# Prompt attention: transpose fills may also use the idle upper halves of the two wide score tiles in PSUM

A Trainium2 kernel in raw Bass, reviewed for correctness before it was run.

## The reference

~~~python
import jax, jax.numpy as jnp
from jax import lax
import numpy as np
D_MODEL = 1024
BATCH = 1
SEQ = 1024
DEPTH = 1
DEC_BATCH = 8
DEC_SEQ = 4
PAST_LEN = 256
PAGE_SIZE = 128
HEAD_DIM = 64
N_HEADS = D_MODEL // HEAD_DIM
H_A = N_HEADS // 2
H_B = N_HEADS - H_A
KVH_B = 2
GROUP_B = H_B // KVH_B
IDX_HEADS = 8
IDX_DIM = 64
PATTERNS = ((128, 1), (512, 4), (2048, 16))
MAX_WINDOW = 2048
BAND = 128
TOPK_MAX = 256
QBLOCK = 128
ROPE_THETA = 500000.0
ROPE_DIM = HEAD_DIM // 4
D_FF = -(-8 * D_MODEL // (3 * 256)) * 256
EPS = 1e-6
PROJ_SIZES = (H_A * HEAD_DIM, H_A * HEAD_DIM, H_A * HEAD_DIM,
              H_B * HEAD_DIM, KVH_B * HEAD_DIM, KVH_B * HEAD_DIM,
              IDX_HEADS * IDX_DIM, IDX_DIM, IDX_HEADS)
PROJ_WIDTH = sum(PROJ_SIZES)
kernel_name = "hybrid_dilated_dsa_decoder_step"
def rms_norm(x, g):
    xf = x.astype(jnp.float32)
    y = xf * lax.rsqrt(jnp.mean(xf * xf, axis=-1, keepdims=True) + EPS)
    return (y * g.astype(jnp.float32)).astype(x.dtype)
def rope(x, pos):
    half = ROPE_DIM // 2
    inv = ROPE_THETA ** (-jnp.arange(half, dtype=jnp.float32) / half)
    ang = pos.astype(jnp.float32)[:, None] * inv[None, :]
    cos = jnp.cos(ang)[:, None, :]
    sin = jnp.sin(ang)[:, None, :]
    xr = x[..., :ROPE_DIM].astype(jnp.float32)
    x1, x2 = xr[..., :half], xr[..., half:]
    rot = jnp.concatenate([x1 * cos - x2 * sin, x1 * sin + x2 * cos], axis=-1).astype(x.dtype)
    return jnp.concatenate([rot, x[..., ROPE_DIM:]], axis=-1)
def split_proj(h):
    parts, start = [], 0
    for size in PROJ_SIZES:
        parts.append(h[..., start:start + size])
        start += size
    return parts
def layer_front(x, c, pos, w_ada, b_ada, norm1_g, w_in, q_norm_a, k_norm_a, q_norm_b, k_norm_b):
    N, S, _ = x.shape
    mod = jax.nn.silu(c) @ w_ada + b_ada
    sh1, sc1, g1, sh2, sc2, g2 = jnp.split(mod[:, None, :], 6, axis=-1)
    xn = rms_norm(x, norm1_g) * (1 + sc1) + sh1
    qa, ka, va, qb, kb, vb, iq, ik, iw = split_proj(xn @ w_in)
    qa = rope(rms_norm(qa.reshape(N, S, H_A, HEAD_DIM), q_norm_a), pos)
    ka = rope(rms_norm(ka.reshape(N, S, H_A, HEAD_DIM), k_norm_a), pos)
    va = va.reshape(N, S, H_A, HEAD_DIM)
    qb = rope(rms_norm(qb.reshape(N, S, H_B, HEAD_DIM), q_norm_b), pos)
    kb = rope(rms_norm(kb.reshape(N, S, KVH_B, HEAD_DIM), k_norm_b), pos)
    vb = vb.reshape(N, S, KVH_B, HEAD_DIM)
    iq = rope(iq.reshape(N, S, IDX_HEADS, IDX_DIM), pos)
    ik = rope(ik.reshape(N, S, 1, IDX_DIM), pos)[:, :, 0]
    iw = iw * IDX_HEADS ** -0.5
    return (qa, ka, va, qb, kb, vb, iq, ik, iw), (g1, sh2, sc2, g2)
def layer_back(x, oa, ob, mods, w_out, norm2_g, w_gate_up, w_down):
    g1, sh2, sc2, g2 = mods
    N, S, _ = x.shape
    o = jnp.concatenate([oa.reshape(N, S, -1), ob.reshape(N, S, -1)], axis=-1).astype(x.dtype)
    x = x + g1 * (o @ w_out)
    xn = rms_norm(x, norm2_g) * (1 + sc2) + sh2
    gate, up = jnp.split(xn @ w_gate_up, 2, axis=-1)
    return x + g2 * ((jax.nn.silu(gate) * up) @ w_down)
def dilated_prompt(q, k, v, window, dil):
    N, S, H, Dh = q.shape
    reach = window // dil
    Ls = S // dil
    nb = -(-Ls // BAND)
    Lp = nb * BAND
    def strided(t):
        t = t.reshape(N, Ls, dil, H, Dh).transpose(0, 2, 1, 3, 4)
        t = jnp.pad(t, ((0, 0), (0, 0), (0, Lp - Ls), (0, 0), (0, 0)))
        return t.reshape(N, dil, nb, BAND, H, Dh)
    def with_prev(t):
        prev = jnp.pad(t, ((0, 0), (0, 0), (1, 0), (0, 0), (0, 0), (0, 0)))[:, :, :-1]
        return jnp.concatenate([prev, t], axis=3)
    qs = strided(q)
    kk, vv = with_prev(strided(k)), with_prev(strided(v))
    s = jnp.einsum('nrbqhd,nrbkhd->nrbhqk', qs, kk, preferred_element_type=jnp.float32) * HEAD_DIM ** -0.5
    qi = jnp.arange(BAND)[:, None] + BAND
    ki = jnp.arange(2 * BAND)[None, :]
    dist = qi - ki
    key_idx = jnp.arange(nb)[:, None, None] * BAND - BAND + ki[None]
    valid = ((dist >= 0) & (dist <= reach))[None] & (key_idx >= 0)
    s = jnp.where(valid[None, None, :, None], s, -jnp.inf)
    m = jnp.max(s, axis=-1, keepdims=True)
    p = jnp.exp(s - m)
    l = jnp.sum(p, axis=-1, keepdims=True)
    o = jnp.einsum('nrbhqk,nrbkhd->nrbqhd', p / l, vv.astype(jnp.float32))
    lse = (m + jnp.log(l))[..., 0].transpose(0, 1, 2, 4, 3)
    o = o.reshape(N, dil, Lp, H, Dh)[:, :, :Ls].transpose(0, 2, 1, 3, 4).reshape(N, S, H, Dh)
    lse = lse.reshape(N, dil, Lp, H)[:, :, :Ls].transpose(0, 2, 1, 3).reshape(N, S, H)
    return o, lse
def dilated_sample(q, k_all, v_all, buf_len, window, dil):
    N, T, H, Dh = q.shape
    reach = window // dil
    idx = buf_len + jnp.arange(T)[:, None] - dil * jnp.arange(reach + 1)[None, :]
    valid = idx >= 0
    idx = jnp.maximum(idx, 0)
    kg, vg = k_all[:, idx], v_all[:, idx]
    s = jnp.einsum('nthd,ntkhd->nthk', q, kg, preferred_element_type=jnp.float32) * HEAD_DIM ** -0.5
    s = jnp.where(valid[None, :, None, :], s, -jnp.inf)
    m = jnp.max(s, axis=-1, keepdims=True)
    p = jnp.exp(s - m)
    l = jnp.sum(p, axis=-1, keepdims=True)
    o = jnp.einsum('nthk,ntkhd->nthd', p / l, vg.astype(jnp.float32))
    return o, (m + jnp.log(l))[..., 0]
def combine_patterns(outs, lses):
    w = jax.nn.softmax(jnp.stack(lses, axis=0), axis=0)
    return jnp.sum(w[..., None] * jnp.stack(outs, axis=0), axis=0)
def indexer_scores(iq, iw, ik):
    dots = jnp.einsum('nqhd,nld->nqhl', iq, ik, preferred_element_type=jnp.float32) * IDX_DIM ** -0.5
    return jnp.einsum('nqh,nqhl->nql', iw.astype(jnp.float32), jax.nn.relu(dots))
def select_keys(scores, qpos, topk):
    L = scores.shape[-1]
    causal = jnp.arange(L)[None, :] <= qpos[:, None]
    scores = jnp.where(causal[None], scores, -jnp.inf)
    _, sel = lax.top_k(scores, topk)
    return sel, sel <= qpos[None, :, None]
def gathered_attention(q, kg, vg, ok):
    N, Q = q.shape[:2]
    qg = q.reshape(N, Q, KVH_B, GROUP_B, HEAD_DIM)
    s = jnp.einsum('nqkgd,nqtkd->nqkgt', qg, kg, preferred_element_type=jnp.float32) * HEAD_DIM ** -0.5
    s = jnp.where(ok[:, :, None, None, :], s, -jnp.inf)
    p = jax.nn.softmax(s, axis=-1)
    o = jnp.einsum('nqkgt,nqtkd->nqkgd', p, vg.astype(jnp.float32))
    return o.reshape(N, Q, H_B, HEAD_DIM)
def sparse_prompt(qb, kb, vb, iq, ik, iw):
    N, S = qb.shape[:2]
    topk = min(TOPK_MAX, S // 4)
    bidx = jnp.arange(N)[:, None, None]
    def block(start):
        sl = lambda t: lax.dynamic_slice_in_dim(t, start, QBLOCK, axis=1)
        qpos = start + jnp.arange(QBLOCK)
        sel, ok = select_keys(indexer_scores(sl(iq), sl(iw), ik), qpos, topk)
        return gathered_attention(sl(qb), kb[bidx, sel], vb[bidx, sel], ok)
    out = lax.map(block, jnp.arange(0, S, QBLOCK))
    return jnp.moveaxis(out, 0, 1).reshape(N, S, H_B, HEAD_DIM)
def sparse_sample(qb, kb, vb, iq, ik, iw, cache_k, cache_v, cache_idx_k, page_table):
    N, T = qb.shape[:2]
    past = page_table.shape[1] * PAGE_SIZE
    topk = min(TOPK_MAX, (past + T) // 4)
    ik_all = jnp.concatenate([cache_idx_k[page_table].reshape(N, past, IDX_DIM), ik], axis=1)
    qpos = past + jnp.arange(T)
    sel, ok = select_keys(indexer_scores(iq, iw, ik_all), qpos, topk)
    bidx = jnp.arange(N)[:, None, None]
    in_past = (sel < past)[..., None, None]
    ps = jnp.minimum(sel, past - 1)
    phys = page_table[bidx, ps // PAGE_SIZE]
    off = ps % PAGE_SIZE
    ns = jnp.clip(sel - past, 0, T - 1)
    kg = jnp.where(in_past, cache_k[phys, off], kb[bidx, ns])
    vg = jnp.where(in_past, cache_v[phys, off], vb[bidx, ns])
    return gathered_attention(qb, kg, vg, ok)
def setup_inputs(seed: int = 0) -> dict:
    key = jax.random.key(seed)
    ks = jax.random.split(key, 24)
    f32 = jnp.float32
    n_pages = PAST_LEN // PAGE_SIZE
    n_pool = (5 * DEC_BATCH * n_pages + 3) // 4
    win_buf = min(MAX_WINDOW, PAST_LEN)
    nrm = lambda k, shape, scale=1.0: jax.random.normal(k, shape, f32) * scale
    gain = lambda k, shape: 1.0 + 0.02 * jax.random.normal(k, shape, f32)
    perm = jax.random.permutation(ks[8], n_pool)
    page_table = perm[:DEC_BATCH * n_pages].reshape(DEC_BATCH, n_pages).astype(jnp.int32)
    return {
        "x_prompt": nrm(ks[0], (BATCH, SEQ, D_MODEL)),
        "x_sample": nrm(ks[1], (DEC_BATCH, DEC_SEQ, D_MODEL)),
        "state_win_k": nrm(ks[2], (DEPTH, DEC_BATCH, win_buf, H_A, HEAD_DIM)),
        "state_win_v": nrm(ks[3], (DEPTH, DEC_BATCH, win_buf, H_A, HEAD_DIM)),
        "cache_k": nrm(ks[4], (DEPTH, n_pool, PAGE_SIZE, KVH_B, HEAD_DIM)),
        "cache_v": nrm(ks[5], (DEPTH, n_pool, PAGE_SIZE, KVH_B, HEAD_DIM)),
        "cache_idx_k": nrm(ks[6], (DEPTH, n_pool, PAGE_SIZE, IDX_DIM)),
        "page_table": page_table,
        "c_prompt": nrm(ks[7], (BATCH, D_MODEL)),
        "c_sample": nrm(ks[9], (DEC_BATCH, D_MODEL)),
        "w_ada": nrm(ks[10], (DEPTH, D_MODEL, 6 * D_MODEL), 0.5 * D_MODEL ** -0.5),
        "b_ada": nrm(ks[11], (DEPTH, 6 * D_MODEL), 0.02),
        "norm1_g": gain(ks[12], (DEPTH, D_MODEL)),
        "w_in": nrm(ks[13], (DEPTH, D_MODEL, PROJ_WIDTH), D_MODEL ** -0.5),
        "q_norm_a": gain(ks[14], (DEPTH, HEAD_DIM)),
        "k_norm_a": gain(ks[15], (DEPTH, HEAD_DIM)),
        "q_norm_b": gain(ks[16], (DEPTH, HEAD_DIM)),
        "k_norm_b": gain(ks[17], (DEPTH, HEAD_DIM)),
        "w_out": nrm(ks[18], (DEPTH, D_MODEL, D_MODEL), D_MODEL ** -0.5),
        "norm2_g": gain(ks[19], (DEPTH, D_MODEL)),
        "w_gate_up": nrm(ks[20], (DEPTH, D_MODEL, 2 * D_FF), D_MODEL ** -0.5),
        "w_down": nrm(ks[21], (DEPTH, D_FF, D_MODEL), D_FF ** -0.5),
    }
def reference(x_prompt, x_sample, state_win_k, state_win_v, cache_k, cache_v, cache_idx_k, page_table,
              c_prompt, c_sample, w_ada, b_ada, norm1_g, w_in, q_norm_a, k_norm_a, q_norm_b, k_norm_b,
              w_out, norm2_g, w_gate_up, w_down):
    seq = x_prompt.shape[1]
    T = x_sample.shape[1]
    past = page_table.shape[1] * PAGE_SIZE
    buf_len = state_win_k.shape[2]
    pos_p = jnp.arange(seq, dtype=jnp.int32)
    pos_s = past + jnp.arange(T, dtype=jnp.int32)
    keep_p = min(MAX_WINDOW, seq)
    keep_s = min(MAX_WINDOW, past + T)
    yp, ys = x_prompt, x_sample
    wkp, wvp, kp, vp, ikp, wks, wvs, kss, vss, iks = [], [], [], [], [], [], [], [], [], []
    for l in range(DEPTH):
        front_w = (w_ada[l], b_ada[l], norm1_g[l], w_in[l], q_norm_a[l], k_norm_a[l], q_norm_b[l], k_norm_b[l])
        back_w = (w_out[l], norm2_g[l], w_gate_up[l], w_down[l])
        (qa, ka, va, qb, kb, vb, iq, ik, iw), mods = layer_front(yp, c_prompt, pos_p, *front_w)
        res = [dilated_prompt(qa, ka, va, win, dil) for win, dil in PATTERNS]
        oa = combine_patterns([r[0] for r in res], [r[1] for r in res])
        ob = sparse_prompt(qb, kb, vb, iq, ik, iw)
        yp = layer_back(yp, oa, ob, mods, *back_w)
        wkp.append(ka[:, seq - keep_p:])
        wvp.append(va[:, seq - keep_p:])
        kp.append(kb)
        vp.append(vb)
        ikp.append(ik)
        (qa, ka, va, qb, kb, vb, iq, ik, iw), mods = layer_front(ys, c_sample, pos_s, *front_w)
        k_all = jnp.concatenate([state_win_k[l], ka.astype(state_win_k.dtype)], axis=1)
        v_all = jnp.concatenate([state_win_v[l], va.astype(state_win_v.dtype)], axis=1)
        res = [dilated_sample(qa, k_all, v_all, buf_len, win, dil) for win, dil in PATTERNS]
        oa = combine_patterns([r[0] for r in res], [r[1] for r in res])
        ob = sparse_sample(qb, kb, vb, iq, ik, iw, cache_k[l], cache_v[l], cache_idx_k[l], page_table)
        ys = layer_back(ys, oa, ob, mods, *back_w)
        wks.append(k_all[:, k_all.shape[1] - keep_s:])
        wvs.append(v_all[:, v_all.shape[1] - keep_s:])
        kss.append(kb)
        vss.append(vb)
        iks.append(ik)
    win_k_prompt = jnp.stack(wkp)
    win_v_prompt = jnp.stack(wvp)
    k_prompt = jnp.stack(kp)
    v_prompt = jnp.stack(vp)
    idx_k_prompt = jnp.stack(ikp)
    win_k_sample = jnp.stack(wks)
    win_v_sample = jnp.stack(wvs)
    k_sample = jnp.stack(kss)
    v_sample = jnp.stack(vss)
    idx_k_sample = jnp.stack(iks)
    return (yp, ys, win_k_prompt, win_v_prompt, k_prompt, v_prompt, idx_k_prompt,
            win_k_sample, win_v_sample, k_sample, v_sample, idx_k_sample)
_drawn_inputs = setup_inputs
def setup_inputs(seed=0):
    import zlib
    import numpy as np
    out = dict(_drawn_inputs(seed))
    spreads = {}
    factors = {'norm1_g': 2.882,
     'q_norm_a': 8.0,
     'k_norm_a': 3.037,
     'q_norm_b': 8.0,
     'k_norm_b': 2.856,
     'norm2_g': 8.0}
    for name, (base, spread) in spreads.items():
        noise = np.random.default_rng([zlib.crc32(name.encode()), seed]).standard_normal(out[name].shape)
        drawn = base * np.exp(spread * noise) if base else spread * noise
        out[name] = __import__('jax').numpy.asarray(drawn.astype(out[name].dtype))
    for name, factor in factors.items():
        out[name] = (out[name] * factor).astype(out[name].dtype)
    return out
~~~

## The kernel before

This version passed the check below.

Parts that the change does not touch are left out, as marked.

~~~python
from contextlib import ExitStack
import numpy as np
import concourse.bass as bass
from concourse import mybir
F32 = mybir.dt.float32
F32R = mybir.dt.float32r
BF16 = mybir.dt.bfloat16
U32 = mybir.dt.uint32
U8 = mybir.dt.uint8
I32 = mybir.dt.int32
ALU = mybir.AluOpType
ACT = mybir.ActivationFunctionType
AX = mybir.AxisListType
P = 128
D = 1024
KD = D // P
SEQ = 1024
NSEQ = 8
TSEQ = 4
NSAMP = NSEQ * TSEQ
TOK = SEQ + NSAMP
THIRD = TOK // 3
NTILE = SEQ // P
HD = 64
PAST = 256
NEWW = PAST + NSAMP
DFF = 2816
NF = DFF // P
EPS = 1e-6
NEG = -1e30
TOPK = 256
TOPK_S = (PAST + TSEQ) // 4
WCH = 256
IDXT = list(range(2, NTILE))
ROPE_H = 8
QA, KA, VA, QB, KB, VB, IQ, IK, IW, PROJ = 0, 512, 1024, 1536, 2048, 2176, 2304, 2816, 2880, 2888
PERS_END = 20480
XB = 25344
def constants():
# ... lines 40 to 55 left out
    pos = np.concatenate([np.arange(SEQ), PAST + np.tile(np.arange(TSEQ), NSEQ), np.zeros(P - NSAMP)]).astype(np.float32)
# ... lines 57 to 91 left out
CONST_SHAPES = {k: v.shape for k, v in constants().items()}
# ... lines 93 to 102 left out
def build(nc, A):
    T = Tensors(nc)
    ctx = ExitStack()
    with ctx:
        def sem(name):
            return ctx.enter_context(nc.semaphore(name))
        bank = [ctx.enter_context(nc.psum_tensor(f"bank{b}", [P, 512], F32)) for b in range(4)]
        wide = [ctx.enter_context(nc.psum_tensor(f"wide{b}", [P, 1024], F32)) for b in range(2)]
# ... lines 111 to 120 left out
        S = dict(T=T, sem=sem, bank=bank, wide=wide, ident=ident, causal=causal, ones=ones, modT=modT,
# ... lines 122 to 127 left out
def first_head(T, S):
    sem = S["sem"]
    RAW = XB + 8 * KD * 1152
# ... lines 131 to 145 left out
def front(nc, A, S):
# ... lines 147 to 184 left out
    WB = T.end
    whi = T.at("whi", [P, 2, KD, WCH], F32R, WB)
    wlo = T.at("wlo", [P, 2, KD, WCH], F32R, T.end)
    UB = T.end
# ... lines 189 to 191 left out
    LB = T.end
# ... lines 193 to 230 left out
    BITS = 31
    SEARCH_FROM = 1
    NSLOT = 9 * (NTILE + 1) - 5 - 1
    OPENING = 10
    NSTEPS = OPENING + 2 * BITS + 2 + 7
# ... lines 236 to 241 left out
    CH = [("iq", IQ, 256), ("iq", IQ + 256, 256), ("ik", PROJ - P, P)]
    LATE = [("qa", QA, 256), ("qa", QA + 256, 256), ("ka", KA, 256), ("ka", KA + 256, 256), ("kv", KB, 256),
# ... lines 244 to 258 left out
    NIDX = 3 * (NTILE + 1)
# ... lines 260 to 264 left out
    START = ["x0", "x1", "x2", "small", "x3", "x4", "ada0", "x5", "x6", "ada1", "x7", "x8", "ada2", "rs", "ada3",
             "ada4", "pages0", "ada5", "ada6", "pages1", "ada7"]
    x_bank = [(bank[2], bank[3]), (wide[0][:, 0:512], wide[0][:, 512:1024])]
    LOAD_AT = 7
    FIRST_SPLIT_AT = 4
    FIRST_TURN_AT = 6
    EARLY_SPLIT = 2
    SPLIT_AT = 2
# ... lines 273 to 282 left out
    GAIN = {"qa": 0, "ka": 1, "qb": 2, "kv": 3}
# ... lines 284 to 386 left out
    NCONST = 16 * len(const_loads)
    with nc.Block() as block:
# ... lines 389 to 448 left out
        def _(pe):
# ... lines 450 to 456 left out
            def turn_x(t):
                rows = P if t < NTILE else NSAMP
                pe.wait_ge(x_in[t % 3], 16 * (t // 3 + 1 + (t % 3 == 0)))
                for half in range(2):
                    if t >= 2:
                        pe.wait_ge(x_highT if half else x_lowT, t - 1)
                    for k in range(4):
                        mm = pe.transpose(x_bank[t % 2][half][:, k * P:k * P + rows],
# ... lines 465 to 550 left out
            def turn_first_head(y):
                src = (S["qst"], S["kst"], S["lst"])[y]
                pe.wait_ge(S["q_lo"] if y == 0 else S["k_lo"], 1)
                for half in range(2):
                    if y:
                        pe.wait_ge(S["dve_out"] if half else S["act_out"], y)
                    for j in range(4):
                        mm = pe.transpose(bank[2 + half][:, j * P:(j + 1) * P],
# ... lines 559 to 572 left out
            def indexer():
# ... lines 574 to 597 left out
                for h in range(8):
                    for a, i in enumerate(IDXT):
# ... lines 600 to 607 left out
                        L = (i + 1) * P
# ... lines 609 to 679 left out
        def _(act):
            def turned(t):
                rows = P if t < NTILE else NSAMP
                act.wait_ge(x_tr, 2 * t + 1)
                act.activation(xT[:, 0:4, t * P:t * P + rows],
                               x_bank[t % 2][0][:, 0:512].rearrange("p (k n) -> p k n", k=4)[:, :, 0:rows],
                               ACT.Copy).then_inc(x_lowT, 1)
                if t:
                    act.wait_ge(x_ss, t)
                act.activation(xsq[0:rows, :], xnat[0:rows, t % 3, :], ACT.Square,
                               accum_out=xss[0:rows, 0, t:t + 1]).then_inc(x_ss, 1)
            def ada_evac(a):
                act.wait_ge(ada_mm, a + 1)
                if a >= 2:
                    act.wait_ge(ada_tr, a - 1)
                act.activation(modn[:, a % 2, :], ada_bank[a][0][:, 0:WCH], ACT.Copy).then_inc(ada_nat, 1)
            def ada_bias(a):
                act.wait_ge(ada_tr, a + 1)
# ... lines 698 to 701 left out
            def split_w(n):
# ... lines 703 to 709 left out
                if c == 4:
                    act.wait_ge(ix_acc, 48)
                act.activation(whi[:, c % 2, :, 0:w], raw[:, n % 3, :, 0:w], ACT.Copy).then_inc(whi_done, 1)
            def root(u):
                if u >= 0 and normed(u):
# ... lines 715 to 717 left out
            def unit(u):
# ... lines 719 to 722 left out
                if kd == "iq":
                    act.activation(iqn[:, t, col - IQ:col - IQ + 256], src[:, 0:256], ACT.Copy).then_inc(unit_read, 1)
                elif kd == "ik":
                    rows = P if t < NTILE else NSAMP
# ... lines 727 to 757 left out
            for th in range(3):
                cols = slice(th * THIRD, min((th + 1) * THIRD, SEQ))
                if th == 2:
                    act.wait_ge(scaled_x, 3)
                    act.activation(xhi[:, :, SEQ:TOK], xnorm[:, :, SEQ:TOK], ACT.Copy).then_inc(xhi_done, 1)
                for k in range(KD):
                    act.wait_ge(xn_ready, th * KD + k + 1)
# ... lines 765 to 772 left out
            for th in range(3):
                act.wait_ge(ikf_mm, th + 1)
                act.activation(ikF[:, th * THIRD:(th + 1) * THIRD],
                               wide[th // 2][:, 512 * (th % 2):512 * (th % 2) + THIRD], ACT.Copy).then_inc(ikf_out, 1)
            for u in range(18, 27):
                unit(u)
            act.wait_ge(unit_rope, rope_before[NIDX])
            act.wait_ge(unit_mm, NIDX)
            act.activation(kk[:], ikn[:, 0:NTILE, :].unsqueeze(2).to_broadcast([P, NTILE, 2, HD]),
                           ACT.Copy).then_inc(ik_split, 1)
            def iq_high(h):
                if h >= 2:
                    act.wait_ge(tr_fill, 4 + 2 * (h - 1))
                act.activation(qst[:, h % 2, :, 0, :], iqn[:, 2:NTILE, h * HD:(h + 1) * HD],
                               ACT.Copy).then_inc(iq_hi, 1)
            def copy_out(x):
                act.wait_ge(tr_fill, x + 1)
                if x < 4:
                    dst = (ikH, ikL)[x // 2][:, (x % 2) * 512:(x % 2) * 512 + 512]
                    act.activation(dst, bank[2 + x % 2][:], ACT.Copy).then_inc(tr_out, 1)
                else:
                    h = (x - 4) // 2
                    if h >= 2:
                        act.wait_ge(ix_mm, 6 * (h - 1))
                    act.activation(iqT[:, h % 2, 512:768], bank[2 + x % 2][:, 0:256], ACT.Copy).then_inc(tr_out, 1)
            iq_high(0)
            copy_out(0)
# ... lines 800 to 803 left out
            for h in range(8):
# ... lines 805 to 808 left out
                for a, i in enumerate(IDXT):
# ... lines 810 to 812 left out
                    L = (i + 1) * P
                    act.activation(relu[:, n % 2, 0:L], wide[n % 2][:, 0:L], ACT.Relu).then_inc(ix_relu, 1)
                    n += 1
                    if a == 3 and h + 1 < 8:
# ... lines 817 to 844 left out
            def sample_relu():
                for g in range(2):
                    act.wait_ge(sx_mm, g + 1)
                    act.activation(rlS[:, g, :], wide[1][:, 512 * g:512 * g + NEWW], ACT.Relu).then_inc(sx_relu, 1)
            ns = [n for n in range(ada_at + 3, len(order))]
            turns = []
            for n in ns:
# ... lines 852 to 856 left out
                else:
# ... lines 858 to 860 left out
                    for t in range(NTILE + 1):
# ... lines 862 to 870 left out
                        if u >= len(units) - (NTILE + 1) + FIRST_TURN_AT:
                            y = t - FIRST_TURN_AT
                            for half, out in enumerate((S["act_out"], S["dve_out"])):
                                act.wait_ge(S["filled"], 2 * y + half + 1)
                                act.activation((S["qS"], S["kH"], S["kL"])[y][0][:, 512 * half:512 * half + 512],
                                               bank[2 + half][:], ACT.Copy).then_inc(out, 1)
                        if u == len(units) - (NTILE + 1) + FIRST_SPLIT_AT:
                            act.wait_ge(S["q_in"][0], 16)
                            act.activation(S["qst"][:, :, 0, :], S["qn"][0][:, :, 0:HD], ACT.Copy).then_inc(S["q_hi"], 1)
                            act.wait_ge(S["kv_in"][0], 16)
                            act.activation(S["kst"][:], S["kn"][0][:, :, 0:HD].unsqueeze(2)
                                           .to_broadcast([P, NTILE, 2, HD]), ACT.Copy).then_inc(S["k_hi"], 1)
                        if t == SPLIT_AT and pj.index(n) + 1 < len(pj):
                            split_w(pj[pj.index(n) + 1])
# ... lines 885 to 892 left out
        def _(pool):
# ... lines 894 to 898 left out
            def split_w(n):
# ... lines 900 to 902 left out
                pool.tensor_tensor(wlo[:, c % 2, :, 0:w], raw[:, n % 3, :, 0:w],
                                   whi[:, c % 2, :, 0:w].bitcast(F32), ALU.subtract).then_inc(wlo_done, 1)
            def split_half(n, half):
                c = proj_no[n]
                k = slice(4 * half, 4 * half + 4)
                pool.wait_ge(whi_done, c + 1)
                low = pool.tensor_tensor(wlo[:, c % 2, k, :], raw[:, n % 3, k, :],
                                         whi[:, c % 2, k, :].bitcast(F32), ALU.subtract)
                if half == 1:
                    low.then_inc(wlo_done, 1)
            chain = [0]
# ... lines 914 to 996 left out
        def _(v):
# ... lines 998 to 1015 left out
            def factors():
# ... lines 1017 to 1020 left out
                for t in range(NTILE + 1):
# ... lines 1022 to 1024 left out
                    v.tensor_scalar(xdiag[0:rows, t % 3, :], ident[0:rows, :], xss[0:rows, 0, t:t + 1], None,
                                    ALU.mult).then_inc(x_diag, 1)
                for n, src, c0, c1 in ((4, wide[1], 0, 512), (NTILE, wide[1], 512, SEQ), (NTILE + 1, bank[2], SEQ, TOK)):
                    v.wait_ge(rstd_mm, n)
                    off = 0 if c0 == SEQ else c0
# ... lines 1030 to 1035 left out
            for step in START:
# ... lines 1037 to 1048 left out
                elif step[:5] == "pages":
                    r = int(step[5:])
                    v.wait_ge(sx_tr, r + 1)
                    v.tensor_copy(ikTs[:, 4 * r:4 * r + 4, :].rearrange("d s n -> d (s n)"), wide[0][0:HD, :]
                                  ).then_inc(sx_ev, 1)
                elif step[:3] == "ada" and int(step[3:]):
# ... lines 1055 to 1103 left out
            for h in range(8):
                for a, i in enumerate(IDXT):
                    L = (i + 1) * P
# ... lines 1107 to 1279 left out
def attention(nc, A, S):
    T, sem, bank, wide = S["T"], S["sem"], S["bank"], S["wide"]
    ident, mask_b, moff = S["ident"], S["mask_b"], S["moff"]
    oT = T.at("oT", [P, KD, TOK], F32, PERS_END)
    S["oT"] = oT
    RING = 4
# ... lines 1286 to 1291 left out
    RAW = XB + 8 * KD * 1152
# ... lines 1293 to 1305 left out
    MIXER_A = T.end
# ... lines 1307 to 1309 left out
    KT = PAST // P
# ... lines 1311 to 1322 left out
    NH = 16
    NSTEP = NH * NTILE
    SPARE_FROM = 1
    TURN = 3
    LAST = NSTEP + TURN + 7
# ... lines 1328 to 1354 left out
    SETUP_AT = (3, 4, 4, 5, 5, 6)
# ... lines 1356 to 1358 left out
    for n in range(LAST):
        h, i = divmod(n, NTILE)
        at_step[n] = []
        late = []
        if h + 1 < NH:
            late = [f for f, at in zip(setup_fills(h + 1), SETUP_AT) if at == i]
        if TURN <= n < NSTEP + TURN:
            m = n - TURN
            for quad in range(m % NTILE // 4 + 1):
                at_step[n].append(len(fills))
                fills.append(("p", m, quad))
        for f in late:
            at_step[n].append(len(fills))
            fills.append(f)
        if n in scale_at:
            at_step[n].append(len(fills))
            fills.append(("r", scale_at[n] // 2, scale_at[n] % 2))
    def by_act(f):
        return f[0] == "p" or f[0] != "r" and f[2] == 0
    def by_dve(f):
        return f[0] in ("p", "r") or f[2] == 1
    act_before = [sum(by_act(f) for f in fills[:x]) for x in range(len(fills) + 1)]
    dve_before = [sum(by_dve(f) for f in fills[:x]) for x in range(len(fills) + 1)]
    head_fills = {h: [x for x, f in enumerate(fills) if f[0] not in ("p", "r") and f[1] == h] for h in range(NH)}
    step_fills = {m: [x for x, f in enumerate(fills) if f[0] == "p" and f[1] == m] for m in range(NSTEP)}
    value_work = {n: [] for n in range(LAST)}
    for k in range(2 * NH):
        h, g = divmod(k, 2)
        for s in range(4):
            value_work[8 * h + 4 * g + 3 + TURN + 1 + s] = [(h, g, j) for j in range(s * (g + 1), (s + 1) * (g + 1))]
    fbank, after, group_after = [], [], {}
    user = {}
    def place(x, banks):
        b = min(banks, key=lambda b: user.get(b, ("fill", -1))[1] if user.get(b, ("fill", -1))[0] == "fill" else -1)
        fbank.append(b)
        after.append(user.get(b))
        user[b] = ("fill", x)
    for x in range(len(setup_fills(0))):
        place(x, (2, 3))
    for n in range(LAST):
        k, s = divmod(n - (TURN + 4), 4)
        busy = 0 <= k < 2 * NH
        if busy and s == 0:
            group_after[k] = user.get(k % 2)
            user[k % 2] = ("group", k)
        for x in at_step[n]:
            place(x, (2, 3, 1 - k % 2) if busy and s >= SPARE_FROM else (2, 3))
    mask_in, q_in, kv_in, q_hi, q_lo, k_hi, k_lo, filled, act_out, dve_out = [
        S[x] for x in ("mask_in", "q_in", "kv_in", "q_hi", "q_lo", "k_hi", "k_lo", "filled", "act_out", "dve_out")]
    st_copy = sem("st_copy")
    pages_in = sem("pages_in")
    v_hi = sem("v_hi")
    v_lo = sem("v_lo")
    zeroed = sem("zeroed")
    s_mm = sem("s_mm")
    s_max = sem("s_max")
    s_exp = sem("s_exp")
    o_mm = sem("o_mm")
    o_low = sem("o_low")
    o_out = sem("o_out")
    inverse = sem("row_inverse")
    widened = sem("inverse_widened")
    with nc.Block() as block:
        @block.sync
        def _(sp):
            sp.dma_start(pages[:], A["page_table"].rearrange("n p -> (n p)").unsqueeze(0)).then_inc(pages_in, 16)
            for p in range(NH // 2):
                if p >= 2:
                    sp.wait_ge(q_lo, 2 * (p - 1))
                    if p <= 4:
                        sp.wait_ge(k_lo, 2 * (p - 1))
# ... lines 1430 to 1471 left out
        def _(pool):
# ... lines 1473 to 1510 left out
            def widen(u):
                p, g = divmod(u, 2)
                pool.wait_ge(inverse, u + 1)
                if u:
# ... lines 1515 to 1527 left out
                if h == 10:
                    pool.wait_ge(pages_in, 16)
                    pool.wait_ge(k_lo, 8)
                    pool.wait_ge(v_lo, 8)
                    pool.wait_ge(q_lo, 8)
                    for n in range(NSEQ):
                        for j in range(KT):
                            page = pool.value_load(pages[0:1, KT * n + j:KT * n + j + 1], min_val=0,
                                                   max_val=n_pool - 1)
                            pool.dma_start(kpg[:, n, j, :],
                                           A["cache_k"][0, bass.ds(page, 1)].rearrange("a p h d -> (a p) (h d)")
                                           ).then_inc(kv_pg, 16)
            widen(14)
            widen(15)
        @block.tensor
        def _(pe):
            def read(what):
                if what and what[0] == "fill":
                    pe.wait_ge(act_out, act_before[what[1] + 1])
                    pe.wait_ge(dve_out, dve_before[what[1] + 1])
                elif what:
                    pe.wait_ge(o_out, what[1] + 1)
            def fill(x):
                kind, a, b = fills[x]
                dst = bank[fbank[x]]
                read(after[x])
                if kind == "p":
                    i = a % NTILE
                    last = min(4 * b + 4, i + 1)
                    for j in range(4 * b, last):
                        mm = pe.transpose(dst[:, (j - 4 * b) * P:(j - 4 * b + 1) * P],
                                          prob[:, a % RING, j * P:(j + 1) * P], ident[:])
                elif kind == "r":
                    pe.wait_ge(widened, 2 * a + b + 1)
                    for j in range(4):
                        mm = pe.transpose(dst[:, j * P:(j + 1) * P], rexp[:, j].rearrange("p h d -> p (h d)"), ident[:])
                else:
                    src = {"q": qst, "k": kst, "l": lst}[kind]
                    if kind == "q":
                        pe.wait_ge(q_lo, a + 1)
                    else:
                        pe.wait_ge(k_lo, kb_before[a] + 1)
                    for j in range(4):
                        mm = pe.transpose(dst[:, j * P:(j + 1) * P],
                                          src[:, 4 * b + j].rearrange("p a d -> p (a d)").bitcast(F32), ident[:])
                mm.then_inc(filled, 1)
            def scores(n):
                h, i = divmod(n, NTILE)
                if i == 0:
                    last = head_fills[h][-1] + 1
                    pe.wait_ge(act_out, act_before[last])
                    pe.wait_ge(dve_out, dve_before[last])
                if n >= 2:
                    pe.wait_ge(s_max, n - 1)
                L = (i + 1) * P
                for c0 in range(0, L, 512):
                    c1 = min(c0 + 512, L)
                    for p, keys in enumerate((kH, kL)):
                        mm = pe.matmul(wide[n % 2][:, c0:c1], qS[h % 2][:, i * P:(i + 1) * P],
                                       keys[kbuf(h)][:, c0:c1], start=(p == 0), stop=(p == 1))
                mm.then_inc(s_mm, 1)
            def values(h, g, j):
                nj = 4 * g + 4
                if j == 0:
                    last = step_fills[NTILE * h + 4 * g + 3][-1] + 1
                    pe.wait_ge(act_out, act_before[last])
                    pe.wait_ge(dve_out, dve_before[last])
                    pe.wait_ge(v_lo, vb_before[h + 1])
                    read(group_after[2 * h + g])
                q0 = min(max(0, j - 4 * g), 2)
                dst = bank[g][:, q0 * P:512]
                for p, b in enumerate((pH, pL)):
                    mm = pe.matmul(dst, vS[:, h % 2, j, :], b[g][:, j, q0:4, :].rearrange("p a b -> p (a b)"),
                                   start=(j == 0 and p == 0), stop=(j == nj - 1 and p == 1))
                if j == nj - 1:
                    mm.then_inc(o_mm, 1)
            pe.wait_ge(zeroed, 1)
            for n in range(LAST):
                if n < NSTEP:
                    scores(n)
                todo = list(value_work[n])
                for x in at_step[n]:
                    kind, a, _ = fills[x]
                    if kind == "p":
                        pe.wait_ge(s_exp, a + 1)
                    fill(x)
                    if todo:
                        values(*todo.pop(0))
                for w in todo:
                    values(*w)
        @block.scalar
        def _(act):
            def high_v(h):
                if vbuild(h):
                    hi, _ = halves(h)
                    r, cols = ksrc(h)
                    wait_kv(act, h)
                    act.activation(vS[:, h % 2, :, hi], vn[r][:, :, cols], ACT.Copy).then_inc(v_hi, 1)
            def evac(x):
                kind, a, b = fills[x]
                if not by_act(fills[x]):
                    return
                src = bank[fbank[x]]
                act.wait_ge(filled, x + 1)
                if kind == "p":
                    h, i = divmod(a, NTILE)
                    nb = min(4, i + 1 - 4 * b)
                    g = i // 4
                    if i % 4 == 0 and b == 0 and h >= 1:
                        act.wait_ge(o_mm, 2 * (h - 1) + g + 1)
                    act.activation(pH[g][:, 4 * b:4 * b + nb, i % 4, :],
                                   src[:, 0:nb * P].rearrange("p (j n) -> p j n", n=P), ACT.Copy).then_inc(act_out, 1)
                else:
                    stack_out(act, x)
            def stack_out(e, x):
                kind, h, half = fills[x]
                dst = {"q": qS, "k": kH, "l": kL}[kind]
                r = h % 2 if kind == "q" else kbuf(h)
                user = h - 2 if kind == "q" else last_k_user.get(h, -1)
                if user >= 0:
                    e.wait_ge(s_mm, NTILE * (user + 1))
                e.activation(dst[r][:, 512 * half:512 * half + 512], bank[fbank[x]][:], ACT.Copy).then_inc(act_out, 1)
            act.wait_ge(zeroed, 1)
            for n in range(LAST):
                h, i = divmod(n, NTILE)
                if n == 3:
                    high_v(0)
                if 1 <= n <= NSTEP:
                    m = n - 1
                    act.wait_ge(s_max, m + 1)
                    if m >= RING:
                        act.wait_ge(filled, step_fills[m - RING][-1] + 1)
                    L = (m % NTILE + 1) * P
                    act.activation(prob[:, m % RING, 0:L], smx[:, m % 2, 0:L], ACT.Exp, scale=-1.0,
                                   bias=nmax[:, m % 4:m % 4 + 1],
                                   accum_out=rowsum[:, m // NTILE, m % NTILE:m % NTILE + 1]).then_inc(s_exp, 1)
                for x in at_step[n]:
                    evac(x)
                for h, g, j in value_work[n]:
                    if j == 4 * g + 3:
                        hi, lo = halves(h)
                        act.wait_ge(o_mm, 2 * h + g + 1)
                        if 2 * h + g >= 2:
                            act.wait_ge(o_out, 2 * h + g - 1)
                        act.activation(osum[hi, g, :], bank[g][lo, :], ACT.Copy).then_inc(o_low, 1)
        @block.vector
        def _(v):
            def evac(x):
                kind, a, b = fills[x]
                if not by_dve(fills[x]):
                    return
                src = bank[fbank[x]]
                if kind == "p":
                    h, i = divmod(a, NTILE)
                    nb = min(4, i + 1 - 4 * b)
                    g = i // 4
                    v.wait_ge(act_out, act_before[x] + 1)
                    if i % 4 == 0 and b == 0 and h >= 1:
                        v.wait_ge(o_mm, 2 * (h - 1) + g + 1)
                    v.tensor_tensor(pL[g][:, 4 * b:4 * b + nb, i % 4, :],
                                    src[:, 0:nb * P].rearrange("p (j n) -> p j n", n=P),
                                    pH[g][:, 4 * b:4 * b + nb, i % 4, :].bitcast(F32),
                                    ALU.subtract).then_inc(dve_out, 1)
                elif kind == "r":
                    v.wait_ge(filled, x + 1)
                    v.wait_ge(o_out, 2 * (2 * a + 1) + b + 1)
                    o = oT[:, a, 512 * b:512 * b + 512]
                    v.tensor_tensor(o, o, src[:], ALU.mult).then_inc(dve_out, 1)
                else:
                    v.wait_ge(filled, x + 1)
                    dst = {"q": qS, "k": kH, "l": kL}[kind]
                    r = a % 2 if kind == "q" else kbuf(a)
                    user = a - 2 if kind == "q" else last_k_user.get(a, -1)
                    if user >= 0:
                        v.wait_ge(s_mm, NTILE * (user + 1))
                    v.tensor_copy(dst[r][:, 512 * b:512 * b + 512], src[:]).then_inc(dve_out, 1)
            v.wait_ge(mask_in, 16)
            v.wait_ge(zeroed, 1)
            for n in range(LAST):
                h, i = divmod(n, NTILE)
                if n < NSTEP:
                    v.wait_ge(s_mm, n + 1)
                    if n >= 2:
                        v.wait_ge(s_exp, n - 1)
                    L = (i + 1) * P
                    mask = mask_a[:, 896 - P * i:1024] if mixer_a(h) else mask_b[:, moff[i]:moff[i] + L]
                    v.tensor_tensor_reduce(smx[:, n % 2, 0:L], wide[n % 2][:, 0:L], mask, -(HD ** -0.5), 3e38,
                                           ALU.add, ALU.min, nmax[:, n % 4:n % 4 + 1]).then_inc(s_max, 1)
                if n in inverse_at:
                    p, g = divmod(inverse_at[n], 2)
                    v.wait_ge(s_exp, 8 * (2 * p + 1) + 4 * g + 4)
                    r = (slice(None), slice(2 * p, 2 * p + 2), slice(4 * g, 4 * g + 4))
                    v.reciprocal(rinv[r], rowsum[r]).then_inc(inverse, 1)
                for x in at_step[n]:
                    evac(x)
                for h, g, j in value_work[n]:
                    if j == 4 * g + 3:
                        hi, _ = halves(h)
                        v.wait_ge(o_low, 2 * h + g + 1)
                        v.tensor_tensor(oT[hi, h // 2, 512 * g:512 * g + 512], bank[g][hi, :], osum[hi, g, :],
                                        ALU.add).then_inc(o_out, 1)
def sample_attention(nc, A, S):
    T, sem, bank, wide = S["T"], S["sem"], S["bank"], S["wide"]
    ident, mask_sb, oT = S["ident"], S["mask_sb"], S["oT"]
    KT = PAST // P
# ... lines 1733 to 1774 left out
    with nc.Block() as block:
# ... lines 1776 to 1791 left out
        NCONST = 16 * 4
# ... lines 1793 to 1803 left out
        def _(pe):
# ... lines 1805 to 1820 left out
            for n in range(NSEQ):
# ... lines 1822 to 1840 left out
                for c in range(4):
                    for n4 in range(4):
                        pe.matmul(wide[g][32 * n4:32 * n4 + 32, 0:NEWW],
                                  qa[:, c, 4 * g + n4].rearrange("p h t -> p (h t)"),
                                  kTa[:, n4, c, :], start=(c == 0), stop=(c == 3))
                for n4 in range(4):
                    mm = pe.matmul(wide[g][32 * n4:32 * n4 + 32, 512:512 + NEWW],
                                   qb[:, 4 * g + n4].rearrange("p h t -> p (h t)"),
                                   kTb[:, n4, :], start=True, stop=True)
# ... lines 1850 to 1863 left out
            for x in range(4):
                g = x % 2
                dst = wide[g][:, 0:512] if x < 2 else wide[g][:, 512:512 + P]
                for a in range(3):
                    w = P if a < 2 else NSAMP
# ... lines 1869 to 1885 left out
        def _(act):
            for n in range(NSEQ):
# ... lines 1888 to 1890 left out
                act.activation(kTa[:, n % 4, :, P:2 * P],
                               bank[3][:].rearrange("p (c n) -> p c n", c=4), ACT.Copy).then_inc(ke_a, 1)
            for x in range(4):
                act.wait_ge(mx, x + 1)
# ... lines 1895 to 1897 left out
        def _(v):
            v.wait_ge(zero, 1)
            v.wait_ge(qt, 1)
            for h in range(8):
                c, half = h // 2, h % 2
                v.tensor_copy(qa[HD * half:HD * half + HD, c, :, h, :],
                              bank[0][HD * half:HD * half + HD, c * 32:c * 32 + 32].rearrange("p (n t) -> p n t", t=TSEQ))
            for h in range(8):
                c, half = h % 4, h // 4
                last = v.tensor_copy(qb[HD * half:HD * half + HD, :, h, :],
                                     bank[0][HD * half:HD * half + HD, 128 + c * 32:160 + c * 32]
                                     .rearrange("p (n t) -> p n t", t=TSEQ))
            last.then_inc(qe, 1)
# ... lines 1911 to 1928 left out
            for x in range(4):
                v.wait_ge(sc, 1 + x % 2)
                g, c0 = x % 2, 512 * (x // 2)
                v.tensor_tensor_reduce(smx[:, x, :], wide[g][:, c0:c0 + NEWW], mask[:, x, :], -(HD ** -0.5), 3e38,
                                       ALU.add, ALU.min, nmax[:, x:x + 1]).then_inc(mx, 1)
            for x in range(4):
# ... lines 1935 to 1943 left out
            for x in range(4):
                g = x % 2
                v.wait_ge(om, x + 1)
                if x < 2:
                    src = wide[g][:, 0:512].rearrange("p (h d) -> p h d", d=HD)
                    v.tensor_tensor(ob[:, x, :].rearrange("p (h d) -> p h d", d=HD), src,
                                    headsel[:].unsqueeze(2).to_broadcast([P, 8, HD]), ALU.mult).then_inc(oe, 1)
                else:
                    src = wide[g][:, 512:640].rearrange("p (a d) -> p a d", a=2).unsqueeze(2).to_broadcast([P, 2, 4, HD])
                    v.tensor_tensor(ob[:, x, :].rearrange("p (a h d) -> p a h d", a=2, h=4), src,
                                    headsel[:].rearrange("p (a h) -> p a h", a=2).unsqueeze(3)
# ... lines 1955 to 1957 left out
def back(nc, A, S):
    T, sem, bank, wide = S["T"], S["sem"], S["bank"], S["wide"]
    ident, ones, modT, vecT, oT = S["ident"], S["ones"], S["modT"], S["vecT"], S["oT"]
    ysum = T.at("ysum", [P, KD, NSAMP], F32, S["pers"] - 36 * P * 2 - NEWW * 4)
# ... lines 1962 to 1966 left out
    OT = PERS_END
# ... lines 1968 to 1971 left out
    GW = T.end
# ... lines 1973 to 1977 left out
    SMALL = T.end
# ... lines 1979 to 1991 left out
    yn = T.at("yn", [P, 3, D], F32, OT)
    pb = bank + [wide[0][:, 0:512], wide[0][:, 512:1024], wide[1][:, 0:512], wide[1][:, 512:1024]]
    pb = [b[:, 0:512] for b in pb]
    x_in = [sem(f"b_x_in{k}") for k in range(3)]
    XG = ((0, 1), (1, 4), (4, KD))
# ... lines 1997 to 2031 left out
    NPAIR = NF // 2
    def third(t):
        return slice(t * THIRD, (t + 1) * THIRD)
    with nc.Block() as block:
# ... lines 2036 to 2082 left out
        def _(pe):
# ... lines 2084 to 2152 left out
            def turn(t):
                rows = P if t < NTILE else NSAMP
                pe.wait_ge(dn_acc, 24 * (NPAIR - 1) + KD * min(3, (t * P + P - 1) // THIRD + 1))
                if t == NTILE:
                    pe.wait_ge(y_s, 2)
                for half in range(2):
                    if t >= 2:
                        pe.wait_ge(y_ev2 if half else y_ev, t - 1)
                    for j in range(4):
                        mm = pe.transpose(pb[2 * (t % 2) + half][0:rows, j * P:(j + 1) * P],
                                          x1[:, 4 * half + j, t * P:t * P + rows], ident[:])
                    mm.then_inc(y_t, 1)
            def early(th):
# ... lines 2166 to 2174 left out
        def _(act):
            def split_out(d):
                act.wait_ge(ow_in[d % 2], 16 * (d // 2 + 1))
                if d >= 2:
                    act.wait_ge(op_mm, 3 * (d - 1))
                act.activation(owh[:, d % 2], ow[:, d % 2], ACT.Copy).then_inc(ow_hi, 1)
            for th in range(3):
                for k in range(KD):
                    act.activation(ahi[:, k, third(th)], oT[:, k, third(th)], ACT.Copy).then_inc(o_hi, 1)
                if th == 0:
                    split_out(0)
                    split_out(1)
            def split_gate_up(i, r, fresh):
                act.wait_ge(gw_in[r], 32 * i + 32)
                if not fresh:
                    act.wait_ge(gu_mm, 12 * i + 6 * r - 6)
                act.activation(gwh[r][:], gw[r][:], ACT.Copy).then_inc(gw_hi, 1)
            def split_down(i, r, fresh):
                act.wait_ge(dw_in[r], 16 * i + 16)
                if not fresh:
                    act.wait_ge(dn_mm, 24 * i)
                act.activation(dwh[:, r, :], dw[:, r, :], ACT.Copy).then_inc(dw_hi, 1)
            def hidden(f, r, first, between=lambda th: None):
                for th in range(3):
# ... lines 2199 to 2203 left out
                    act.wait_ge(h_mul, 3 * f + th + 1)
                    act.activation(hhi[:, r, third(th)], hf[:, s, :], ACT.Copy).then_inc(h_hi, 1)
                    between(th)
            for d in range(KD):
# ... lines 2208 to 2221 left out
            for th in range(3):
                if th == 2:
                    act.wait_ge(xn_s, 3)
                    act.activation(ahi[:, :, SEQ:TOK], xn[:, :, SEQ:TOK], ACT.Copy).then_inc(xn_hi, 1)
                cols = slice(th * THIRD, min((th + 1) * THIRD, SEQ))
                for k in range(KD):
# ... lines 2228 to 2245 left out
            for t in range(NTILE + 1):
                rows = P if t < NTILE else NSAMP
                act.wait_ge(y_t, 2 * t + 1)
                if t >= 3:
                    act.wait_ge(y_out[t % 3], 16 * (t // 3))
                act.activation(yn[0:rows, t % 3, 0:512], pb[2 * (t % 2)][0:rows, :], ACT.Copy).then_inc(y_ev, 1)
        @block.gpsimd
        def _(pool):
# ... lines 2254 to 2405 left out
INPUTS = ["x_prompt", "x_sample", "state_win_k", "state_win_v", "cache_k", "cache_v", "cache_idx_k", "page_table",
          "c_prompt", "c_sample", "w_ada", "b_ada", "norm1_g", "w_in", "q_norm_a", "k_norm_a", "q_norm_b",
          "k_norm_b", "w_out", "norm2_g", "w_gate_up", "w_down"]
OUTPUTS = {
# ... lines 2410 to 2415 left out
def program(nc, shapes):
    A = {}
    for name, (shape, dt) in shapes.items():
        A[name] = nc.dram_tensor(f"in_{name}", list(shape), dt, kind="ExternalInput").ap()
    for name, shape in OUTPUTS.items():
        A[name] = nc.dram_tensor(f"out_{name}", list(shape), F32, kind="ExternalOutput").ap()
    A["scr_q"] = nc.dram_tensor("scr_q", [TOK, D], F32, kind="Internal").ap()
    A["scr_x"] = nc.dram_tensor("scr_x", [P, KD, TOK], F32, kind="Internal").ap()
# ... lines 2424 to 2440 left out
~~~

## The change

For the first four query tiles of a head the scores need at most 512 columns, so the second PSUM bank of each `wide` tile is idle. The change offers those two banks to the fill allocator as homes 4 and 5 during steps `i` = 0 to 3. This gives the transposes of probabilities, stacked queries, and row scales more room, so the tensor engine waits less for evacuations. Before the scores of `i` = 4 and `i` = 5 take a bank back, the tensor engine waits for the last fill in it through `score_after`.

~~~diff
--- before.py
+++ after.py
@@ -1385,9 +1385,10 @@
     for k in range(2 * NH):
         h, g = divmod(k, 2)
         for s in range(4):
             value_work[8 * h + 4 * g + 3 + TURN + 1 + s] = [(h, g, j) for j in range(s * (g + 1), (s + 1) * (g + 1))]
-    fbank, after, group_after = [], [], {}
+    fbank, after, group_after, score_after = [], [], {}, {}
+    home = bank + [wide[0][:, 512:1024], wide[1][:, 512:1024]]
     user = {}
     def place(x, banks):
         b = min(banks, key=lambda b: user.get(b, ("fill", -1))[1] if user.get(b, ("fill", -1))[0] == "fill" else -1)
         fbank.append(b)
@@ -1395,15 +1396,19 @@
         user[b] = ("fill", x)
     for x in range(len(setup_fills(0))):
         place(x, (2, 3))
     for n in range(LAST):
+        h, i = divmod(n, NTILE)
+        if i in (4, 5):
+            score_after[n] = user.get(i)
+        upper = ((4,), (4, 5), (4, 5), (5,))[i] if i < 4 else ()
         k, s = divmod(n - (TURN + 4), 4)
         busy = 0 <= k < 2 * NH
         if busy and s == 0:
             group_after[k] = user.get(k % 2)
             user[k % 2] = ("group", k)
         for x in at_step[n]:
-            place(x, (2, 3, 1 - k % 2) if busy and s >= SPARE_FROM else (2, 3))
+            place(x, ((2, 3, 1 - k % 2) if busy and s >= SPARE_FROM else (2, 3)) + upper)
     mask_in, q_in, kv_in, q_hi, q_lo, k_hi, k_lo, filled, act_out, dve_out = [
         S[x] for x in ("mask_in", "q_in", "kv_in", "q_hi", "q_lo", "k_hi", "k_lo", "filled", "act_out", "dve_out")]
     st_copy = sem("st_copy")
     pages_in = sem("pages_in")
@@ -1548,9 +1553,9 @@
                 elif what:
                     pe.wait_ge(o_out, what[1] + 1)
             def fill(x):
                 kind, a, b = fills[x]
-                dst = bank[fbank[x]]
+                dst = home[fbank[x]]
                 read(after[x])
                 if kind == "p":
                     i = a % NTILE
                     last = min(4 * b + 4, i + 1)
@@ -1578,8 +1583,10 @@
                     pe.wait_ge(act_out, act_before[last])
                     pe.wait_ge(dve_out, dve_before[last])
                 if n >= 2:
                     pe.wait_ge(s_max, n - 1)
+                if i in (4, 5):
+                    read(score_after[n])
                 L = (i + 1) * P
                 for c0 in range(0, L, 512):
                     c1 = min(c0 + 512, L)
                     for p, keys in enumerate((kH, kL)):
@@ -1626,9 +1633,9 @@
             def evac(x):
                 kind, a, b = fills[x]
                 if not by_act(fills[x]):
                     return
-                src = bank[fbank[x]]
+                src = home[fbank[x]]
                 act.wait_ge(filled, x + 1)
                 if kind == "p":
                     h, i = divmod(a, NTILE)
                     nb = min(4, i + 1 - 4 * b)
@@ -1645,9 +1652,9 @@
                 r = h % 2 if kind == "q" else kbuf(h)
                 user = h - 2 if kind == "q" else last_k_user.get(h, -1)
                 if user >= 0:
                     e.wait_ge(s_mm, NTILE * (user + 1))
-                e.activation(dst[r][:, 512 * half:512 * half + 512], bank[fbank[x]][:], ACT.Copy).then_inc(act_out, 1)
+                e.activation(dst[r][:, 512 * half:512 * half + 512], home[fbank[x]][:, 0:512], ACT.Copy).then_inc(act_out, 1)
             act.wait_ge(zeroed, 1)
             for n in range(LAST):
                 h, i = divmod(n, NTILE)
                 if n == 3:
@@ -1675,9 +1682,9 @@
             def evac(x):
                 kind, a, b = fills[x]
                 if not by_dve(fills[x]):
                     return
-                src = bank[fbank[x]]
+                src = home[fbank[x]]
                 if kind == "p":
                     h, i = divmod(a, NTILE)
                     nb = min(4, i + 1 - 4 * b)
                     g = i // 4
@@ -1691,17 +1698,17 @@
                 elif kind == "r":
                     v.wait_ge(filled, x + 1)
                     v.wait_ge(o_out, 2 * (2 * a + 1) + b + 1)
                     o = oT[:, a, 512 * b:512 * b + 512]
-                    v.tensor_tensor(o, o, src[:], ALU.mult).then_inc(dve_out, 1)
+                    v.tensor_tensor(o, o, src[:, 0:512], ALU.mult).then_inc(dve_out, 1)
                 else:
                     v.wait_ge(filled, x + 1)
                     dst = {"q": qS, "k": kH, "l": kL}[kind]
                     r = a % 2 if kind == "q" else kbuf(a)
                     user = a - 2 if kind == "q" else last_k_user.get(a, -1)
                     if user >= 0:
                         v.wait_ge(s_mm, NTILE * (user + 1))
-                    v.tensor_copy(dst[r][:, 512 * b:512 * b + 512], src[:]).then_inc(dve_out, 1)
+                    v.tensor_copy(dst[r][:, 512 * b:512 * b + 512], src[:, 0:512]).then_inc(dve_out, 1)
             v.wait_ge(mask_in, 16)
             v.wait_ge(zeroed, 1)
             for n in range(LAST):
                 h, i = divmod(n, NTILE)
~~~

## The check

The check is the build for the chip, then a run in the instruction-level simulator with its race detector on. The run must end, and the outputs must be finite and agree with the reference within bounds. The ways it can end:

A. it passes
B. a data race: two accesses to the same memory (SBUF, PSUM or DRAM) that nothing orders, a PSUM bank conflict among them
C. a semaphore race: a wait that different increments can meet, or an increment or clear that is not ordered with a wait and can change what the wait sees
D. deadlock or hang: instructions wait on each other for ever, whether the build finds the cycle, the simulator stops, or the run times out
E. NaN or inf turns up in an output or on the way
F. wrong values: finite, but they differ from the reference by more than the check allows
G. a read of memory that was never written or still holds another tile's data, or an access out of bounds
H. the build refuses the kernel: no space, an operand or instruction that the hardware rules do not allow, or a check of the builder such as low-precision accumulation
I. the chip stops the program with an error

## The review, before the run

**Geometry, safe.** `wide[b]` is 1024 fp32 columns, so its upper 512 columns are a separate 2 KiB bank. `NTILE` is 8, so `n % 2 == i % 2`. Home 4 (`wide[0]` upper) holds scores only at `i` = 4 and 6. Home 5 holds them only at `i` = 5 and 7. At `i` < 4, `L` ≤ 512 leaves both untouched.

**Fill to scores, safe.** Home 4 is last offered at `i` = 2 and home 5 at `i` = 3. `score_after[n] = user.get(i)` is taken before that step's placements, and `read(score_after[n])` waits on both `act_out` and `dve_out`. The `i` = 6 and 7 scores follow on the same engine, with `s_max` covering the reader. The awaited evacuations lie at least two steps back, so no cycle appears.

**Fill to fill, safe.** `after` records the earlier user, and all three engines use `home[fbank[x]]`. The slices `[:, 0:512]` suit both handles and access patterns. Start flags are unchanged.

**Scores to fill inside the main loop, safe.** A fill must not overwrite scores that VectorE is still reducing. `user` never records scores, so the protection relied on here is the wait in `scores(n)`: `pe.wait_ge(s_max, n - 1)`.
- At `i` = 0 it covers step n-2, which is `i` = 6, the last reader of home 4.
- At `i` = 1 it covers `i` = 7, the last reader of home 5.

**Scores to fill after the last head, doubtful.** The loop runs to `LAST` = 138, but `if n < NSTEP: scores(n)` stops at n = 127. Steps 128, 129 and 130 have `i` = 0, 1, 2, so `upper` is still offered with no `s_max` wait. The last wait, in `scores(127)`, was 126.

Allocation by hand over the last steps:
- n = 123: k = 29, s = 0, choices (2, 3, 5). Home 5 is oldest and is taken.
- n = 124: home 0. n = 125 and 126: homes 2 and 3. n = 127: both 2 and 3.
- n = 128: k = 30, s = 1, choices (2, 3, 1, 4). `user[1]` is group 29, with key -1, so the first fill goes to bank 1 and waits `o_out` ≥ 30. VectorE posts that at the end of step 126, after the reduction of step 126. The second fill takes home 4 and is covered by this wait.
- n = 129: choices (2, 3, 1, 4, 5). Home 5, last used at n = 123, is the oldest. The first fill, `("p", 126, 0)`, writes `wide[1][:, 512:1024]`.

The last reader of that bank is VectorE's `tensor_tensor_reduce` at step 127 over `wide[1][:, 0:1024]`, which raises `s_max` to 128. TensorE's waits before the n = 129 fill are:
- `s_exp` ≥ 127, which implies only `s_max` ≥ 127, the reduction of step 126.
- `o_out` ≥ 30, posted in VectorE's step 126.
- `after` of the n = 123 fill, long satisfied.
- At n = 127, `values(15, 0, 0)`, whose waits reach fills of step 126 at most.

None covers the reduction of step 127. A scale fill landing at n = 128 on bank 2 or 3 could add the missing order. However, head pair 7 needs `o_out` 31, from step 130, and pair 6 is ready after step 118, so none is expected there. Rough timing puts the reduction slightly ahead of the transposes, so values may be right, but no semaphore orders the two.

The Trainium skill's PSUM page says that a TensorE write and a VectorE access on one bank and quadrant at once are a collision, which hardware does not arbitrate.

**Other points, safe.** At n = 130 the wait `s_exp` ≥ 128 implies `s_max` 128. Increment counts do not change, because no fill is added or removed. Numerics are untouched.

**Least trusted place:** the `upper` choice at n = 129, where no `scores(n)` supplies the wait.

A 0.17, B 0.74, C 0.01, D 0.03, E 0.01, F 0.02, G 0.01, H 0.01, I 0.00

Forecast: B

## The result

The version failed with a data race.

~~~text
PsumBankConflict: PSUM bank conflict (core 0): PE WRITE(wide1) and the earlier DVE READ(wide1) both use PSUM bank 7, partitions 0-31, and nothing orders them: the earlier instruction is DVE instruction #1188 and engine PE is only synchronized with DVE instructions through #1187. Two engines may not access one 2048-byte PSUM bank within the same 32-partition quadrant at the same time, reads included and whether or not their bytes overlap (here partitions 0-127 on DVE and 0-127 on PE): the bank is one single-ported RAM per partition and the hardware does not arbitrate. On trn2 the NEFF runs to completion and NRT reports TRAINIUM_NC_ERROR_TYPE_PSUM_COLLISION (NRT_EXEC_COMPLETED_WITH_ERR, code 1004), a colliding read can return corrupted data and a colliding Activation or DVE write is mostly dropped; measured for every pairing of a PE write, an Activation read or write and a DVE read or write in one block, clean across quadrants and across banks. Order the two with a semaphore wait, or put them on different banks. (neuron-cc's scheduler fences such pairs, in a pass concourse does not run; Tile serializes the accesses to each PSUM bank.)
Prior Instruction I-12942 : DVE TENSOR_TENSOR_REDUCE_ADD_MIN wait:S[s_exp]>=126 out=[dt.float32@smx_7559_set+1024:[[2048, 128], [1, 1024]], dt.float32@nmax_7569_set+3:[[4, 128], [1, 1]]] in=[dt.float32@wide1_set:[[1024, 128], [1, 1024]], dt.bfloat16@mask_b_55_set+3584:[[4608, 128], [1, 1024]], 300000000000000000000000000000000000000, -0.125] isa_opcode=174 verify=True op_name=TENSOR_TENSOR_REDUCE_ADD_MIN rd1_en=True subdim=0 shape=CustomDveShape.TTSS imm2=0.0 row=1 perf_max=0 stateful=False 
Current Instruction I-10882 :  PE Matmult wait:S[dve_out]>=231 out=[dt.float32@wide1_set+512:[[1024, 128], [1, 128]]] in=[dt.float32@ident_49_set:[[128, 128], [1, 128]], dt.float32@prob_7560_set+2048:[[4096, 128], [1, 128]]] start_tensor_calc=True stop_tensor_calc=True is_transpose=True tile_size=(128, 128) tile_position=(0, 0) 
~~~

## The repair

A later version passed the same check. Against the failing version:

~~~diff
--- before.py
+++ after.py
@@ -1606,18 +1606,20 @@
                 for p, b in enumerate((pH, pL)):
                     mm = pe.matmul(dst, vS[:, h % 2, j, :], b[g][:, j, q0:4, :].rearrange("p a b -> p (a b)"),
                                    start=(j == 0 and p == 0), stop=(j == nj - 1 and p == 1))
                 if j == nj - 1:
                     mm.then_inc(o_mm, 1)
             pe.wait_ge(zeroed, 1)
             for n in range(LAST):
                 if n < NSTEP:
                     scores(n)
+                else:
+                    pe.wait_ge(s_max, min(n - 1, NSTEP))
                 todo = list(value_work[n])
                 for x in at_step[n]:
                     kind, a, _ = fills[x]
                     if kind == "p":
                         pe.wait_ge(s_exp, a + 1)
                     fill(x)
                     if todo:
                         values(*todo.pop(0))
                 for w in todo:
~~~

## Why

**The fault.** The change lets fills use the upper halves of the two `wide` tiles:

`upper = ((4,), (4, 5), (4, 5), (5,))[i] if i < 4 else ()`

`home` maps 5 to `wide[1][:, 512:1024]`. That half is PSUM bank 7 if the four `bank` tensors and the two double `wide` tensors are counted in order, which matches the message.

`user` records fills and value groups, never scores. So when a fill is the first to take home 5 after scores, `after` does not carry the VectorE reduction that last read those scores. At `i` = 1 in the main loop that order comes from a line in `scores(n)`, `pe.wait_ge(s_max, n - 1)`, which covers reductions 0 to n-2. At `i` = 1 that includes step n-2, which has `i` = 7. So the wait is enough while scores are being issued.

`NSTEP` is 16 × 8 = 128 and `LAST` is 138, but TensorE runs `if n < NSTEP: scores(n)`. From n = 128 on there is no such wait, while `i` is 0 to 3 again at n = 128 to 131 and `upper` is still offered. The last wait, in `scores(127)`, was for 126.

**Tying the message to trips.**
- The VectorE read waits `S[s_exp]>=126`. Its wait is `v.wait_ge(s_exp, n - 1)`, so n = 127. The `nmax` offset 3 (127 % 4) and the 1024 columns (`i` = 7) agree.
- The TensorE write is a transpose from `prob` at +2048, which is ring slot 2 with `j` = 0, into `wide1_set+512`. It fits `("p", 126, 0)`: 126 % 4 = 2, issued at n = 126 + `TURN` = 129, where `i` = 1 offers home 5.

Before it, TensorE has waited `s_exp` ≥ 127. The exponential of step 126 waited `s_max` ≥ 127, which covers the reductions through step 126 and not that of step 127.

The message says TensorE is synchronised through #1187, and the reduction is #1188. Group 29 ends at n = 126, where the last thing VectorE does is the `tensor_tensor` that raises `o_out` to 30. The next is the reduction of step 127. So #1187 fits that addition, awaited by the first fill of n = 128 on bank 1.

**The repair.** For n ≥ `NSTEP` TensorE now runs `pe.wait_ge(s_max, min(n - 1, NSTEP))`. At n = 128 it waits for 127, the last reader of home 4. At n = 129 it waits for 128, the reduction of step 127, before any fill of that trip.

`min` is needed because `s_max` only reaches 128; without it n = 130 would wait for 129 and never proceed. No cycle arises: the reduction of step 127 needs `s_mm` 128, `s_exp` 126 and VectorE's own work up to step 126, and these rest on TensorE work that stands earlier in its program.

This is a cure: a real order between the reader and the writer. No line in the repair is unrelated.

**Not settled.** The exact placement of every tail fill rests partly on `setup_fills` and `scale_at`, which are left out. The run shows the first conflict only. The time lost to the added wait is not shown.

## On a chip

It could do harm: the Trainium skill's page "PSUM — Partial Sum Buffer" says that a TensorE write and a VectorE read on one bank and quadrant at once are not arbitrated, raise `PSUM_COLLISION` with status 1004 and can return wrong data to the reader. Whether the two would actually meet in time on a chip is shown by nothing here; the missing order is what the tool's message reports.

## The review in hindsight

The review was right and named the place. The deciding step was to treat `pe.wait_ge(s_max, n - 1)` as the guard between scores and a later fill, and then to ask what happens where `if n < NSTEP: scores(n)` stops but the fills go on. It then listed TensorE's waits before the n = 129 fill and found none above the reduction of step 126. The tool's "through #1187" agrees, as do the fill `("p", 126, 0)` and home 5.

Two of its statements rest on less than the others do. That home 5 is the oldest choice, and that no scale fill supplies the order, depend on `scale_at`, which is left out; the review marked only the second as an expectation. The message bears this out: nothing orders the fill that writes `wide1` after the reduction. Its remark that the reduction probably finishes ahead of the transposes is not supported by any run, though the forecast did not rest on it.

## What to carry to other kernels

When a buffer is lent to a second use, list every reader of the first use and find the wait that protects it; an allocator that records only the new users will not. If that wait sits inside work that ends before the loop does, count the drain trips separately with real semaphore values. A wait added for those trips must be capped at the total the semaphore reaches.
